# A change to a kernel

A Trainium2 kernel in Tile. Each change is traced through the code before it is run; then its result is given, and at the end why.

## The inputs

From the reference program:

~~~python
D_MODEL = 1024
BATCH = 1
SEQ = 256
DEPTH = 1
HEAD_DIM = 64
ROT_DIM = HEAD_DIM // 4
ROPE_THETA = 500000.0
NORM_EPS = 1e-6
NSA_HEADS = 8
NSA_KV_GROUPS = 2
NSA_GROUP_SIZE = NSA_HEADS // NSA_KV_GROUPS
CMP_BLOCK = 32
CMP_STRIDE = 16
SEL_BLOCK = 64
SEL_TOPN = 16
WINDOW = 512
NSA_Q_CHUNK = 32
MOBA_HEADS = 8
MOBA_BLOCK = 256
MOBA_TOPK = 3
MOBA_Q_CHUNK = 16
D_FF = 4 * D_MODEL
NSA_WIDTH = NSA_HEADS * HEAD_DIM
KV_WIDTH = NSA_KV_GROUPS * HEAD_DIM
MOBA_WIDTH = MOBA_HEADS * HEAD_DIM
OFF_KV = NSA_WIDTH
OFF_GN = OFF_KV + 6 * KV_WIDTH
OFF_M = OFF_GN + 3 * NSA_HEADS
OFF_GM = OFF_M + 3 * MOBA_WIDTH
IN_WIDTH = OFF_GM + 2 * D_MODEL
kernel_name = "hybrid_nsa_moba_gated_block"
_drawn_inputs = setup_inputs
def setup_inputs(seed: int = 0) -> dict:
    key = jax.random.key(seed)
    ks = jax.random.split(key, 17)
    f32 = jnp.float32
    def nrm(k, shape, fan_in):
        return jax.random.normal(k, shape, f32) * (fan_in ** -0.5)
    def gain(k, shape):
        return 1.0 + 0.01 * jax.random.normal(k, shape, f32)
    L = DEPTH
    return {
        "x": jax.random.normal(ks[0], (BATCH, SEQ, D_MODEL), f32),
        "norm1_g": gain(ks[1], (L, D_MODEL)),
        "w_in": nrm(ks[2], (L, D_MODEL, IN_WIDTH), D_MODEL),
        "cmp_pe_k": 0.02 * jax.random.normal(ks[3], (L, CMP_BLOCK, HEAD_DIM), f32),
        "cmp_pe_v": 0.02 * jax.random.normal(ks[4], (L, CMP_BLOCK, HEAD_DIM), f32),
        "cmp_k_w1": nrm(ks[5], (L, CMP_BLOCK * HEAD_DIM, HEAD_DIM), CMP_BLOCK * HEAD_DIM),
        "cmp_k_w2": nrm(ks[6], (L, HEAD_DIM, HEAD_DIM), HEAD_DIM),
        "cmp_v_w1": nrm(ks[7], (L, CMP_BLOCK * HEAD_DIM, HEAD_DIM), CMP_BLOCK * HEAD_DIM),
        "cmp_v_w2": nrm(ks[8], (L, HEAD_DIM, HEAD_DIM), HEAD_DIM),
        "w_up_nsa": nrm(ks[9], (L, NSA_WIDTH, D_MODEL), NSA_WIDTH),
        "w_up_moba": nrm(ks[10], (L, MOBA_WIDTH, D_MODEL), MOBA_WIDTH),
        "w_out": nrm(ks[11], (L, D_MODEL, D_MODEL), D_MODEL),
        "norm2_g": gain(ks[12], (L, D_MODEL)),
        "w_ff1": nrm(ks[13], (L, D_MODEL, D_FF), D_MODEL),
        "w_ff2": nrm(ks[14], (L, D_FF, D_MODEL), D_FF),
        "norm_f_g": gain(ks[15], (D_MODEL,)),
    }
def setup_inputs(seed=0):
    import zlib
    import numpy as np
    out = dict(_drawn_inputs(seed))
    spreads = {}
    factors = {'norm1_g': 8.0, 'cmp_pe_k': 24.138, 'cmp_pe_v': 64.0, 'norm2_g': 32.715, 'norm_f_g': 32.15}
    for name, (base, spread) in spreads.items():
        noise = np.random.default_rng([zlib.crc32(name.encode()), seed]).standard_normal(out[name].shape)
        drawn = base * np.exp(spread * noise) if base else spread * noise
        out[name] = __import__('jax').numpy.asarray(drawn.astype(out[name].dtype))
    for name, factor in factors.items():
        out[name] = (out[name] * factor).astype(out[name].dtype)
    return out
~~~

## The kernel

This version passes the check below. Parts that the changes do not touch are left out, as marked.

~~~python
from contextlib import ExitStack
import concourse.bass as bass
import concourse.tile as tile
from concourse import mybir
from concourse._compat import with_exitstack
from concourse.masks import make_identity
F32 = mybir.dt.float32
F32R = mybir.dt.float32r
AF = mybir.ActivationFunctionType
ALU = mybir.AluOpType
AX = mybir.AxisListType.X
NEG = -3.0e38
EPS = 1e-6
NCMP = 15
CHUNKS = (
    [(s, i, n) for i in range(2) for s, n in (("kva", 1536), ("kvb", 1632))]
    + [(s, i, 2048) for s in ("q", "qm", "km", "vm") for i in range(2)]
    + [("gm", i, 2048) for i in range(8)]
    + [("upn", i, 2048) for i in range(2)]
    + [("upm", i, 2048) for i in range(2)]
    + [("wout", i, 2048) for i in range(4)]
    + [("ff1", i, 2048) for i in range(16)]
    + [("ff2", i, 2048) for i in range(16)]
)
NCH = len(CHUNKS)
SEVEN = tuple(range(1, 12))
FOUR = (4, 6, 8, 10)
C_Q, C_QM, C_KM, C_VM, C_GM, C_UPN, C_UPM, C_WOUT, C_FF1, C_FF2 = (
    4, 6, 8, 10, 12, 20, 22, 24, 28, 44)
K_MASK, K_COS, K_SIN, K_CMP, K_BDK, K_BDV, K_IND, K_N = 0, 128, 160, 192, 222, 254, 382, 386
S_PE, S_W2, S_N = 0, 32, 288
@with_exitstack
def hybrid_layer(ctx: ExitStack, tc: tile.TileContext, firstd, gxd, w, w1c, small, const, gf, out):
    nc = tc.nc
    act, dve, pool, pe = nc.scalar, nc.vector, nc.gpsimd, nc.tensor
    PS = bass.MemoryType.PSUM
    wp = ctx.enter_context(tc.tile_pool(name="wp", bufs=3))
    dp = ctx.enter_context(tc.tile_pool(name="dp", bufs=1, space=bass.MemoryType.DRAM))
    cp = ctx.enter_context(tc.tile_pool(name="cp", bufs=1))
    ps = ctx.enter_context(tc.tile_pool(name="ps", bufs=1, space=PS))
    at_stack = ExitStack()
    ap_ = at_stack.enter_context(tc.tile_pool(name="att", bufs=1))
    early_stack = ExitStack()
    ps_e = early_stack.enter_context(tc.tile_pool(name="ps_e", bufs=1, space=PS))
    ctx.enter_context(tc.manual_schedule())
    def bank(tag, name):
        return ps.tile([128, 512], F32, name=name, tag=tag)
    turn = {"acc": ["acc0", "acc1"], "tp": ["tp", "yb"]}
    def next_bank(kind):
        t = turn[kind]
        t.append(t.pop(0))
        return bank(t[-1], kind)
    def acc_tile():
        return next_bank("acc")
    def tp_tile():
        return next_bank("tp")
    pools = {}
    def s_tile(x):
        if "s" not in pools:
            early_stack.close()
            pools["s"] = at_stack.enter_context(tc.tile_pool(name="ps_s", bufs=1, space=PS))
        return pools["s"].tile([128, 2, 512], F32, name="S" + "ab"[x])
    raw, hi, lo = {}, {}, {}
    def seven(c):
        return c >= C_FF2 and c - C_FF2 in SEVEN
    def raw_tile(c):
        raw[c] = wp.tile([128, 2048], F32, name="raw")
    def load_part(c, i, parts, m=1):
        sec, j, n = CHUNKS[c]
        n = 1536 if seven(c) else n
        a, b = i * n // parts, (i + m) * n // parts
        nc.sync.dma_start(raw[c][:, a:b], w[sec][j - (sec == "kva"), :, a:b])
    def load(c):
        if c < NCH:
            raw_tile(c)
            load_part(c, 0, 1)
    def split(c, part, parts=2, which=""):
# ... lines 78 to 80 left out
        if part == 0 and c not in hi:
            hi[c] = wp.tile([128, 2048], F32R, name="whi")
            lo[c] = wp.tile([128, 2048], F32R, name="wlo")
# ... lines 84 to 88 left out
        v = raw[c][:, a:b] if c else raw0[:, part]
        if which != "l":
            act.activation(hi[c][:, a:b], v, AF.Copy)
        if which != "h":
            dve.tensor_tensor(lo[c][:, a:b], v, hi[c][:, a:b].bitcast(F32),
                              op=ALU.subtract)
    zero = nc.const_aps.tensor(0.0, [128, 128], F32)
    warm = bank("yb", "yb")
    for _ in range(7):
        pe.matmul(warm[:, 0:128], zero, zero, start=True, stop=True, skip_group_check=True)
    VD, VS = {}, {}
    def v_blocks(i):
        return (w["ff2"][i].rearrange("p (a n) -> p a n", a=4),
                VD[i].rearrange("p (a n) -> p a n", n=512))
    def v_copy(i):
        VD[i] = dp.tile([128, 2048 if i in FOUR else 1536], F32, name=f"vd{i}")
        b, v = v_blocks(i)
        pool.dma_start(v[:, 0:2], b[:, 0:3:2, :])
        pool.dma_start(v[:, 2], b[:, 2, :])
    def v_add(i):
        b, v = v_blocks(i)
        pool.dma_start(v[:, 0:3], b[:, 3:4, :].to_broadcast([128, 3, 512]), accum_op=ALU.add)
        pool.dma_start(v[:, 2], b[:, 0, :], accum_op=ALU.add)
    def v_fourth(i):
        b, v = v_blocks(i)
        pool.dma_start(v[:, 3], v[:, 2])
        pool.dma_start(v[:, 3], b[:, 1, :], accum_op=ALU.add)
    def v_tile(i):
        if i not in VS:
            if "a" not in VS:
                VS["a"] = FB["p"].tile([128, 2048], F32, name="vv")
            VS[i] = gx[:, 16:] if SEVEN.index(i) % 2 else VS["a"]
        return VS[i]
    def v_load(i, a):
        s = slice(1024 * a, 1024 + (1024 if i in FOUR else 512) * a)
        nc.sync.dma_start(v_tile(i)[:, s], VD[i][:, s])
    ident = cp.tile([128, 128], F32, name="ident")
    make_identity(nc, ident)
    mhalf = cp.tile([128, 4], F32, name="mhalf")
    pool.memset(mhalf, -0.5)
    ones = cp.tile([128, 2], F32, name="ones")
    pool.memset(ones, 1.0)
    act.activation(mhalf[:, 2:4], mhalf[:, 0:2], AF.Exp)
    sm = ap_.tile([128, S_N], F32, name="sm")
    kc_ = ap_.tile([128, K_N], F32, name="kc")
    cp.tile([128, 40], F32, name="gap1")
    glr = ap_.tile([64, 2, 4, 32], F32, name="glr")
    kE = ap_.tile([128, 2, 16, 32], F32, name="kE")
    pcs = ap_.tile([128, 2, 4, 32], F32, name="pcs")
    pool.memset(glr, 0.0)
    pool.memset(kE, 0.0)
    pool.memset(pcs, 0.0)
    w1 = ap_.tile([128, 2, 16, 64], F32, name="w1", tag="w1")
    xsq = ap_.tile([128, 8, 256], F32, name="xsq", tag="early")
    gx = cp.tile([128, 16 + 2048], F32, name="gx")
    xT = gx[:, 16:].rearrange("p (k q) -> p k q", k=8)
    g0x = ap_.tile([128, 64 + 4 * 640], F32, name="g0x")
    x0, raw0 = (g0x[:, 16:16 + 2560].rearrange("p (k c) -> p k c", k=4)[:, :, a:b]
                for a, b in ((0, 256), (256, 640)))
    def load_x(c0, c1):
        nc.sync.dma_start(gx[:, c0:c1], gxd[:, c0:c1])
    def arrived(k, t):
        pool.tensor_copy(t[:, 0:2], x0[:, k, 0:2])
    def load_first(k):
        c0, c1 = (16 + 640 * k if k else 0), 16 + 640 * k + 640
        nc.sync.dma_start(g0x[:, c0:c1], firstd[:, c0:c1])
    raw_tile(1)
    for k in range(4):
        if k == 2:
            load_first(2)
            arrived(0, raw[1][:, 2 * 408:])
        elif k == 3:
            load_first(3)
            arrived(1, raw[1][:, 3 * 408:])
        else:
            load_first(k)
        load_part(1, k, 4)
    raw_tile(2)
    for i in range(2):
        o = 16 + 1024 + 512 * i
        if i == 0:
            arrived(2, gx[:, o:])
        load_x(o, o + 512)
        load_part(2, i, 2)
    nc.sync.dma_start(sm, small)
    nc.sync.dma_start(kc_, const)
    load(3)
    load(4)
    g1, g2 = g0x[:, 0:8], gx[:, 8:16]
    pe_sb = sm[:, S_PE:S_PE + 32].rearrange("p (s l) -> p s l", s=2)
    w2 = sm[0:64, S_W2:S_W2 + 256].rearrange("p (s c) -> p s c", s=2)
    cmask = kc_[:, K_MASK:K_MASK + 128]
    cos = kc_[:, K_COS:K_COS + 32].rearrange("p (t d) -> p t d", t=2)
    sin = kc_[:, K_SIN:K_SIN + 32].rearrange("p (t d) -> p t d", t=2)
    cmpm = kc_[:, K_CMP:K_CMP + 30].rearrange("p (t i) -> p t i", t=2)
    cp.tile([128, 104], F32, name="gap0")
    def act_pair(name, o):
        return (cp.tile([128, 2048 + e], F32R, name=name + n, tag="act" + n.upper())[:, o:o + 2048]
                .rearrange("p (k q) -> p k q", k=8) for n, e in (("h", 128), ("l", 16)))
    hTh, hTl = act_pair("hT", 16)
    def h_part(kt):
        x = x0[:, kt, :] if kt < 4 else xT[:, kt, :]
        if kt > 1:
            act.activation(hTh[:, kt, :], x, AF.Copy, scale=g1[:, kt:kt + 1])
        else:
            dve.tensor_scalar(hTh[:, kt, :], x, g1[:, kt:kt + 1], None, op0=ALU.mult)
        dve.scalar_tensor_tensor(hTl[:, kt, :], x, g1[:, kt:kt + 1],
                                 hTh[:, kt, :].bitcast(F32), op0=ALU.mult, op1=ALU.subtract)
    stat = cp.tile([128, 8], F32, name="stat")
    rstd = cp.tile([128, 2], F32, name="rstd")
    hrstd = stat[:, 4:6]
    def row_squares(i):
        a = slice(4 * i, 4 * i + 4)
        act.activation(xsq[:, a], xT[:, a] if i else x0, AF.Square)
    def row_sums(a, b, n):
        dve.tensor_tensor(xsq[:, a:a + n], xsq[:, a:a + n], xsq[:, b:b + n], op=ALU.add)
    def row_norm():
        tp = tp_tile()
        for t in range(2):
            mm(tp[:, 2 * t:2 * t + 2], xsq[:, 0, t * 128:(t + 1) * 128], ones, True, True)
        dve.tensor_scalar(stat[:, 0:2], tp[:, 0:4:2], 1.0 / 1024, EPS, op0=ALU.mult, op1=ALU.add)
        pool.tensor_tensor(rstd, stat[:, 0:2], mhalf[:, 0:2], op=ALU.pow)
        pool.tensor_scalar(hrstd, rstd, 0.5, None, op0=ALU.mult)
    ev = []
    def at(pos, f, *a):
        ev.append((pos, f, a))
    def run_slot(mms):
# ... lines 216 to 224 left out
        while j < len(es):
            es[j][1](*es[j][2])
            j += 1
    def mm(o, l, r, start, stop):
        pe.matmul(o, l, r, start=start, stop=stop, skip_group_check=True)
    def mm3(o, lh, ll, rh, rl, first, last):
        return [lambda: mm(o, lh, rh, first, False),
                lambda: mm(o, lh, rl, False, False),
                lambda: mm(o, ll, rh, False, last)]
    def xstat(c, n, accs, kts):
        r = []
# ... lines 236 to 239 left out
        if c < 2 or c == 3:
            for i, (x, y) in enumerate((((hTh, h), (hTl, h), (hTh, l)) * 4)):
                for t in range(2):
                    k = i // 3
                    r.append(lambda a=accs[t][:, :n], x=x[:, kts[k], t * 128:(t + 1) * 128],
                             y=y[:, k * n:(k + 1) * n], i=i: mm(a, x, y, i == 0 and c < 2, i == 11 and c == 3))
            return r
        for t, k in order:
            kt = kts[k]
            if True:
                lh, ll = (a[:, kt, t * 128:(t + 1) * 128] for a in (hTh, hTl))
                r += mm3(accs[t][:, :n], lh, ll, h[:, k * n:(k + 1) * n],
                         l[:, k * n:(k + 1) * n], kt == 0, kt == 7)
        return r
    def wstat(o, c, off, nk, ncol, ah, al, ks=None, first=0, last=None):
        r = []
        last = nk - 1 if last is None else last
        for k in (range(nk) if ks is None else ks):
            a = k * ncol + off
            r += mm3(o, hi[c][:, a:a + 128], lo[c][:, a:a + 128], ah[:, k, :], al[:, k, :],
                     k == first, k == last)
        return r
    def split_events(c, hs, ls):
        for i in range(2):
            at(hs[i], split, c + 2, i, 2, "h")
        for i in range(2):
            if ls[i] <= 1:
                at(ls[i], split, c + 2, i, 2, "l")
        if ls[1] <= 1 and not seven(c + 2) and not seven(c + 1):
            at(max(ls) + 0.05, load, c + 5)
    def std_events(c):
        if 9 <= c < 20 and c % 2:
            split_events(c, (0.0, 0.06), (0.09, 0.46))
        elif 9 <= c < 20:
            split_events(c, (0.0, 0.45), (0.3, 0.8))
        else:
            split_events(c, (0.0, 0.45), (0.3, 0.46))
    kva = ap_.tile([128, 2, 128], F32, name="kva", tag="kva")
    kcd = ap_.tile([128, 2, 4, 2, 64], F32, name="kcd")
    kvb = ap_.tile([128, 2, 408], F32, name="kvb")
    vm = ap_.tile([128, 2, 512], F32, name="vm")
    tm = {"kva": kva, "kvb": kvb, "vm": vm}
    def evac_tm(sec, t, acc, n):
        if sec == "kcd":
            act.activation(kcd[:, t], acc[:, 0:256].rearrange("p (a d) -> p a d", a=4)[:, :, None, :]
                           .to_broadcast([128, 4, 2, 64]), AF.Copy, scale=rstd[:, t:t + 1])
            return
        if sec == "kva":
            acc = acc[:, 256:384]
        act.activation(tm[sec][:, t, :], acc[:, :n], AF.Copy, scale=rstd[:, t:t + 1])
    def rope(z, nh):
        v = z.rearrange("p t (h d) -> p t h d", d=64)
        b = lambda a: a[:, :, None, :].to_broadcast([128, 2, nh, a.shape[-1]])
        ta = ap_.tile([128, 8, 16], F32, name="ropa")[:, :nh, :]
        tb = ap_.tile([128, 8, 16], F32, name="ropb")[:, :nh, :]
        for t in range(2):
            bb = lambda a: a[:, t, None, :].to_broadcast([128, nh, a.shape[-1]])
            dve.tensor_tensor(ta, v[:, t, :, 0:16], bb(cos), op=ALU.mult)
            dve.tensor_tensor(tb[:, :, 0:8], v[:, t, :, 8:16], bb(sin[:, :, 0:8]), op=ALU.mult)
            dve.tensor_tensor(tb[:, :, 8:16], v[:, t, :, 0:8], bb(sin[:, :, 8:16]), op=ALU.mult)
            dve.tensor_tensor(v[:, t, :, 0:16], ta, tb, op=ALU.add)
    def transp_heads(src, dst, i, q=True):
        tp = tp_tile()
        for j in range(2):
            for t in range(2):
                pe.transpose(tp[:, j * 256 + t * 128:j * 256 + t * 128 + 128],
                             src[:, t, (2 * i + j) * 128:(2 * i + j + 1) * 128], ident)
        v = tp.rearrange("p (a q) -> p a q", a=2)
        ps = slice(2 * i, 2 * i + 2)
        if not isinstance(dst, tuple):
            act.activation(dst[:, ps, :], v, AF.Copy)
            return
        split_evac(v, tuple(d[:, ps, :] for d in dst), q)
    def split_evac(v, dst, q):
        first, h, l = dst
        w = v[:, :, 128:256] if q else v
        act.activation(h, w, AF.Copy)
        act.activation(first, v[:, :, 0:128], AF.Copy)
        dve.tensor_tensor(l, w, h.bitcast(F32), op=ALU.subtract)
    def qk_tiles(name, n, q):
        m = 128 if q else 256
        return (ap_.tile([128, n, 128], F32, name=name + "0"),
                ap_.tile([128, n, m], F32R, name=name + "h"),
                ap_.tile([128, n, m], F32R, name=name + "l"))
    def transp_k(src, dst):
        tp = tp_tile()
        for t in range(2):
            pe.transpose(tp[:, t * 128:(t + 1) * 128], src[:, t, :], ident)
        split_evac(tp[:, None, 0:256], dst, False)
    hid = ap_.tile([128, 64], F32, name="hid")
    bdk = ap_.tile([128, 32], F32, name="bdk")
    bdv = ap_.tile([128, 4, 128], F32, name="bdv")
    pcT = ap_.tile([128, 256], F32, name="pcT")
    gl = ap_.tile([64, 3, 64], F32, name="gl")
    gates = (ap_.tile([128, 56], F32, name="gates")[:, 0:48]
             .rearrange("p (b q t h) -> p b q t h", b=3, q=4, t=2))
    U = {}
    def cmp_gather(s):
        tp = tp_tile()
        for g in range(2):
            for t in range(2):
                pe.transpose(tp[:, g * 256 + t * 128:g * 256 + t * 128 + 128],
                             kcd[:, t, 2 * s + g].rearrange("p a d -> p (a d)"), ident)
        for l2 in range(2):
            p0 = l2 * 64
            v = tp[p0:p0 + 64].rearrange("p (g i l m) -> p g l i m", g=2, l=8, m=2)
            for lh in range(2):
                ls = slice(lh * 8, (lh + 1) * 8)
                o = kE[p0:p0 + 64, s, ls, 0:30].rearrange("p l (g i) -> p g l i", g=2)
                dve.tensor_tensor(
                    o, v[:, :, :, lh:lh + 15, l2],
                    pe_sb[p0:p0 + 64, s, None, ls, None].to_broadcast([64, 2, 8, 15]),
                    op=ALU.add)
    def cmp_mlp1():
        tp = tp_tile()
        for l in range(16):
            for s in range(2):
                g = 32 * (2 * (l % 2) + s)
                mm(tp[g:g + 32, 0:64], kE[:, s, l, :], w1[:, s, l, :], l < 2, l >= 14)
        act.activation(hid, tp[:, 0:64], AF.Copy)
    def cmp_gelu():
        tp = tp_tile()
        for i in range(2):
            mm(tp[0:64, 0:64], hid, ident[:, 64 * i:64 * i + 64], i == 0, i == 1)
        act.activation(gl[:, 0], tp[0:64, 0:64], AF.Copy)
        dve.tensor_tensor(gl[:, 1], gl[:, 0], gl[:, 0], op=ALU.mult)
        dve.tensor_scalar(gl[:, 1], gl[:, 1], 0.044715, 1.0, op0=ALU.mult, op1=ALU.add)
        dve.tensor_tensor(gl[:, 1], gl[:, 1], gl[:, 0], op=ALU.mult)
        act.activation(gl[:, 2], gl[:, 1], AF.Tanh, scale=0.7978845608028654)
    def cmp_gelu_end():
        for s in range(2):
            a, b = (gl[:, i, None, 32 * s:32 * s + 30].to_broadcast([64, 4, 30]) for i in (2, 0))
            dve.scalar_tensor_tensor(glr[:, s, :, 0:30], a, 1.0, b, op0=ALU.add, op1=ALU.mult)
    def cmp_mlp2():
        tk = tp_tile()
        mm(tk[:, 0:32], w2[:, 0, :], glr[:, 0, 0, :], True, True)
        dve.tensor_tensor(bdk, tk[:, 0:32], kc_[:, K_BDK:K_BDK + 32], op=ALU.mult)
        tv = tp_tile()
        mm(tv[:, 0:128], glr[:, 1].rearrange("k p c -> k (p c)"), w2[:, 1, :], True, True)
        for p in range(4):
            dve.scalar_tensor_tensor(bdv[:, p, :], tv[:, 0:128], kc_[:, K_IND + p:K_IND + p + 1],
                                     kc_[:, K_BDV:K_BDV + 128], op0=ALU.mult, op1=ALU.mult)
    def gate_evac():
        for t in range(2):
            g = kvb[:, t, 384:408].rearrange("p (b q h) -> p b q h", b=3, q=4)
            act.activation(gates[:, :, :, t, :], g, AF.Tanh, scale=0.5)
        f = gates.rearrange("p b q t h -> p (b q t h)")
        dve.tensor_scalar(f, f, 1.0, 0.5, op0=ALU.add, op1=ALU.mult)
    qT = ap_.tile([128, 4, 256], F32, name="qT")
    qrT, qmT, kmT = (qk_tiles(n, 4, n != "km") for n in ("qr", "qm", "km"))
    ksT, kwT = (qk_tiles(n, 1, False) for n in ("ks", "kw"))
    st4 = ap_.tile([128, 128], F32, name="st4")[:, 0:64].rearrange("p (a b) -> p a b", a=4)
    def cmp_scores():
        tp = tp_tile()
        for p in range(4):
            mm(tp[32 * p:32 * p + 32, 0:256], bdk, qT[:, p, :], True, True)
        U["sT"] = ap_.tile([128, 256], F32, name="sT", tag="kva")
        act.activation(U["sT"], tp[:, 0:256], AF.Copy)
    def cmp_softmax():
        tp = tp_tile()
        for t in range(2):
            pe.transpose(tp[:, t * 128:(t + 1) * 128], U["sT"][:, t * 128:(t + 1) * 128], ident)
        s4 = tp[:, 0:256].rearrange("q (t p c) -> q t p c", t=2, p=4)[:, :, :, 0:30]
        heads = lambda a: a.rearrange("q p (h i) -> q p h i", h=2)
        for t in range(2):
            dve.tensor_tensor(heads(pcs[:, t, :, 0:30]), heads(s4[:, t]),
                              cmpm[:, t, None, None, :].to_broadcast([128, 4, 2, NCMP]), op=ALU.add)
        s = pcs.rearrange("q t p c -> q (t p) c")[:, :, 0:30].rearrange("q a (h i) -> q a h i", h=2)
        col = lambda i: st4[:, i].rearrange("q (a h) -> q a h", h=2)
        row = lambda i: col(i)[:, :, :, None].to_broadcast([128, 8, 2, NCMP])
        dve.tensor_reduce(col(0), s, op=ALU.max, axis=AX)
        dve.tensor_scalar(st4[:, 0], st4[:, 0], -1.0e30, None, op0=ALU.max)
        dve.tensor_tensor(s, s, row(0), op=ALU.subtract)
        act.activation(s, s, AF.Exp, scale=0.125)
        dve.tensor_reduce(col(1), s, op=ALU.add, axis=AX)
        dve.tensor_scalar(st4[:, 1], st4[:, 1], 1.0e-30, None, op0=ALU.max)
        dve.reciprocal(st4[:, 2], st4[:, 1])
        dve.tensor_tensor(st4[:, 3].rearrange("q (t p h) -> q t p h", t=2, p=4),
                          st4[:, 2].rearrange("q (t p h) -> q t p h", t=2, p=4),
                          gates[:, 0].rearrange("q p t h -> q t p h"), op=ALU.mult)
        dve.tensor_tensor(s, s, row(3), op=ALU.mult)
    def cmp_probs_t():
        tp = tp_tile()
        for t in range(2):
            pe.transpose(tp[:, t * 128:(t + 1) * 128], pcs[:, t].rearrange("q p c -> q (p c)"),
                         ident)
        act.activation(pcT, tp[:, 0:256], AF.Copy)
    yTh = {m: ap_.tile([128, 4, 256], F32R, name=f"yTh{m}") for m in "nm"}
    yTl = {m: ap_.tile([128, 4, 256], F32R, name=f"yTl{m}") for m in "nm"}
    PAIRS = [[("n", p, 1), ("n", p, 2)] for p in range(4)] + [
        [("m", p, 0), ("m", p + 1, 0)] for p in (0, 2)]
    def d_scores(d):
        S = [s_tile(x) for x in range(2)]
        rows = [slice(j * 64, (j + 1) * 64) for j in range(2)]
        late = []
        for x, (kind, p, b) in enumerate(PAIRS[d]):
            qs = qrT if kind == "n" else qmT
            kk, kp = (ksT if b == 1 else kwT, 0) if kind == "n" else (kmT, p)
            for i, (a, b_) in enumerate(((1, 1), (1, 2), (2, 1))):
                for j, r in enumerate(rows):
                    mm(S[x][:, j, 128:384], qs[a][r, p, :], kk[b_][r, kp, :], i == 0, i == 2)
            late += [(S[x][:, j, 0:128], qs[0][r, p, :], kk[0][r, kp, :])
                     for j, r in enumerate(rows)]
        for o, l, r in late:
            mm(o, l, r, True, True)
        U[d] = {"S": S, "P": ap_.tile([128, 4, 384], F32, name="P"),
                "st": ap_.tile([128, 4, 8], F32, name="ust", bufs=2)}
    def d_max(d):
        S, st = U[d]["S"], U[d]["st"]
        for x in range(2):
            v = S[x].rearrange("p j (a b) -> p j a b", a=4)[:, :, 0:3:2, :]
            dve.tensor_tensor(v, v, cmask[:, None, None, :].to_broadcast([128, 2, 2, 128]),
                              op=ALU.add)
            dve.tensor_reduce(st[:, 0, 2 * x:2 * x + 2], S[x][:, :, 0:128], op=ALU.max, axis=AX)
            dve.tensor_reduce(st[:, 0, 4 + 2 * x:6 + 2 * x], S[x][:, :, 128:384], op=ALU.max,
                              axis=AX)
            v = st.rearrange("p a (t x j) -> p a t x j", t=2, x=2)
            dve.tensor_scalar(v[:, 1, :, x], v[:, 0, :, x], -0.125, None, op0=ALU.mult)
    def d_exp(d, x):
        S, st, P = U[d]["S"], U[d]["st"], U[d]["P"]
        for t, a, b in ((0, 0, 128), (1, 128, 384)):
            for j in range(2):
                i = t * 4 + 2 * x + j
                act.activation(P[:, 2 * x + j, a:b], S[x][:, j, a:b], AF.Exp, scale=0.125,
                               bias=st[:, 1, i:i + 1], accum_out=st[:, 2, i:i + 1])
    def d_norm(d):
        st, P = U[d]["st"], U[d]["P"]
        dve.tensor_scalar(st[:, 2], st[:, 2], 1.0e-30, None, op0=ALU.max)
        dve.reciprocal(st[:, 3], st[:, 2])
        kind, p, _ = PAIRS[d][0]
        if kind == "n":
            v = st[:, 3].rearrange("p (t x h) -> p x t h", t=2, x=2)
            for x in range(2):
                dve.tensor_tensor(v[:, x], v[:, x], gates[:, 1 + x, p], op=ALU.mult)
        for t, a, c in ((0, 0, 128), (1, 128, 384)):
            v = P[:, :, a:c]
            dve.tensor_tensor(v, v, st[:, 3, 4 * t:4 * t + 4, None].to_broadcast([128, 4, c - a]),
                              op=ALU.mult)
    def d_trans(d):
        S, P = U[d]["S"], U[d]["P"]
        kind, p, _ = PAIRS[d][0]
        PT = ap_.tile([128, 4, 384], F32, name="PT")
        U[d]["PT"] = PT
        for x in range(2):
            for j in range(2):
                for c in (0, 128, 256):
                    pe.transpose(S[x][:, j, c:c + 128], P[:, 2 * x + j, c:c + 128], ident)
        act.activation(PT[:, 0:2], S[0][:, :, 0:384], AF.Copy)
        dve.tensor_copy(PT[:, 2:4], S[1][:, :, 0:384])
        if d == 0:
            U["y"] = bank("yb", "yb").rearrange("p (a q) -> p a q", a=2)
        if kind == "n":
            mm(U["y"][:, p % 2], bdv[:, p, :], pcT, True, False)
    def d_pv(d):
        PT = U[d]["PT"]
        for x, (kind, p, b) in enumerate(PAIRS[d]):
            y = U["y"][:, p % 2]
            for t, n0 in ((0, 0), (1, 128)):
                for j in range(2):
                    if kind == "n":
                        v = kvb[:, t, b * 128 + j * 64:b * 128 + (j + 1) * 64]
                    else:
                        v = vm[:, t, (2 * p + j) * 64:(2 * p + j + 1) * 64]
                    rhs = PT[:, 2 * x + j, 0:256] if t == 0 else PT[:, 2 * x + j, 256:384]
                    mm(y[j * 64:(j + 1) * 64, n0:256], v, rhs, kind == "m" and t == 0,
                       t == 1 and (kind == "m" or b == 2))
    def d_yevac(d):
        kind, p, _ = PAIRS[d][0]
        n = 1 if kind == "n" else 2
        y = U["y"][:, p % 2:p % 2 + n]
        h, l = yTh[kind][:, p:p + n, :], yTl[kind][:, p:p + n, :]
        act.activation(h, y, AF.Copy)
        dve.tensor_tensor(l, y, h.bitcast(F32), op=ALU.subtract)
    def v_events(c):
        for j, i in enumerate(SEVEN):
            if c == 7 + 16 * j // (len(SEVEN) - 1):
                at(0.2, v_copy, i)
                at(0.7, v_add, i)
    def unit_events(s):
        d = (s - 9) // 2
        if not 9 <= s <= 21:
            return
        if s % 2 == 0:
            at(0.1, d_norm, d)
            at(0.78, d_trans, d)
            return
        if d < 6:
            at(0.1, d_scores, d)
        if d > 0:
            at(0.1, d_pv, d - 1)
        if d < 6:
            at(0.11, d_max, d)
            at(0.2 if s > 12 else 0.5, d_exp, d, 0)
            at(0.22 if s > 12 else 0.52, d_exp, d, 1)
        if d > 0:
            at(0.12, d_yevac, d - 1)
    first = [acc_tile(), acc_tile()]
    second = [ps_e.tile([128, 512], F32, name=f"kvbacc{t}") for t in range(2)]
    for kt in range(4):
        h_part(kt)
# ... lines 540 to 575 left out
                at(0.7, split, 5, k, 2, "h")
        accs = (first, second)[c % 2]
        run_slot(xstat(c, (384, 408)[c % 2], accs, range(2 * c - 2 * (c % 2), 2 * c - 2 * (c % 2) + 4)))
    groups = [("q", C_Q, 512), ("qm", C_QM, 512), ("km", C_KM, 512), ("vm", C_VM, 512)]
    for sec, c0, n in groups:
        if sec in ("q", "qm", "km"):
            tm[sec] = ap_.tile([128, 2, 512], F32, name="qtm", bufs=2)
        if sec == "q":
            accs = [ps_e.tile([128, 512], F32, name=f"{sec}acc{t}") for t in range(2)]
        else:
            accs = [acc_tile(), acc_tile()]
        for i in range(2):
            c = c0 + i
            if c == 4:
                for t in range(2):
                    at(0.0, evac_tm, "kvb", t, second[t], 408)
                at(0.02, cmp_gather, 0)
                at(0.19, cmp_gather, 1)
                at(0.1, split, 5, 0, 2, "l")
                at(0.2, rope, kva, 2)
                at(0.3, split, 5, 1, 2, "l")
                at(0.35, load, 8)
                split_events(c, (0.5, 0.55), (0.8, 0.9))
                at(0.85, cmp_mlp1)
            else:
                std_events(c)
            unit_events(c)
            v_events(c)
            if c == 5:
                at(0.05, gate_evac)
                at(0.1, transp_k, kva, ksT)
                at(0.11, cmp_gelu)
                at(0.12, rope, kvb[:, :, 0:128], 2)
                at(0.13, cmp_gelu_end)
                at(1.0, cmp_mlp2)
            if c == 6:
                at(0.6, load_x, 0, 16 + 1024)
                at(0.35, transp_k, kvb[:, :, 0:128], kwT)
                at(0.68, transp_heads, tm["q"], qT, 0)
                at(0.68, transp_heads, tm["q"], qT, 1)
                at(0.7, rope, tm["q"], 8)
            if c == 7:
                at(0.1, cmp_scores)
                at(0.3, cmp_softmax)
                at(0.55, transp_heads, tm["q"], qrT, 0)
                at(0.55, transp_heads, tm["q"], qrT, 1)
            if c == 8:
                at(0.35, cmp_probs_t)
                at(0.3, rope, tm["qm"], 8)
            if c == 9:
                at(0.45, transp_heads, tm["qm"], qmT, 0)
                at(0.45, transp_heads, tm["qm"], qmT, 1)
            if c == 10:
                at(0.5, rope, tm["km"], 8)
            if c == 11:
                turn["tp"] = ["tp"]
                at(0.02, transp_heads, tm["km"], kmT, 0, False)
                at(0.42, transp_heads, tm["km"], kmT, 1, False)
            if i == 1:
                at(0.49, evac_tm, sec, 0, accs[0], n)
                at(1.0, evac_tm, sec, 1, accs[1], n)
            run_slot(xstat(c, n, accs, range(4 * i, 4 * i + 4)))
    sgs = [ap_.tile([128, 2, 1024], F32, name="sga", tag="early"),
           ap_.tile([128, 2, 1024], F32, name="sgb", tag="w1")]
    def gm_evac(g, t, acc):
        act.activation(sgs[g // 2][:, t, (g % 2) * 512:(g % 2 + 1) * 512], acc, AF.Tanh,
                       scale=hrstd[:, t:t + 1])
    prev = []
    turn["acc"].insert(0, "tp")
    for g in range(4):
        accs = [acc_tile(), acc_tile()]
        for i in range(2):
            c = C_GM + 2 * g + i
            std_events(c)
            unit_events(c)
            v_events(c)
            for f, a in prev:
                at(0.02, f, *a)
            prev = []
            if i == 1:
                at(0.5, gm_evac, g, 0, accs[0])
            run_slot(xstat(c, 512, accs, range(4 * i, 4 * i + 4)))
        prev = [(gm_evac, (g, 1, accs[1]))]
    mxh, mxl = act_pair("mx", 0)
    def upn_evac(t, i, acc):
        v = sgs[0][:, t, i * 512:(i + 1) * 512]
        dve.scalar_tensor_tensor(v, v, 1.0, acc, op0=ALU.add, op1=ALU.mult)
    def upm_evac(t, i, acc, parts=1):
        n = 512 // parts
        for a in range(0, 512, n):
            va, vb = (s[:, t, i * 512 + a:i * 512 + a + n] for s in sgs)
            dve.scalar_tensor_tensor(vb, vb, 1.0, acc[:, a:a + n], op0=ALU.add, op1=ALU.mult)
            dve.tensor_tensor(va, va, vb, op=ALU.add)
    def mix_slices(t, i):
        return (slice(4 * i, 4 * i + 4), slice(t * 128, (t + 1) * 128))
    def mix_t(t, i, tp):
        for j in range(4):
            pe.transpose(tp[:, j * 128:(j + 1) * 128],
                         sgs[0][:, t, (4 * i + j) * 128:(4 * i + j + 1) * 128], ident)
        k, q = mix_slices(t, i)
        U["mx", t, i] = tp.rearrange("p (j q) -> p j q", j=4)
        act.activation(mxh[:, k, q], U["mx", t, i], AF.Copy, scale=0.5)
    def mix_l(t, i):
        k, q = mix_slices(t, i)
        dve.scalar_tensor_tensor(mxl[:, k, q], U["mx", t, i], 0.5, mxh[:, k, q].bitcast(F32),
                                 op0=ALU.mult, op1=ALU.subtract)
    for sec, c0, kind, evac in (("upn", C_UPN, "n", upn_evac), ("upm", C_UPM, "m", upm_evac)):
        for i in range(2):
# ... lines 684 to 696 left out
            for t in range(2):
                for k in range(4):
                    lh, ll = (a[kind][:, k, t * 128:(t + 1) * 128] for a in (yTh, yTl))
                    mms += mm3(accs[t], lh, ll, hi[c][:, k * 512:(k + 1) * 512],
                               lo[c][:, k * 512:(k + 1) * 512], k == 0, k == 3)
            if c == C_UPM:
# ... lines 703 to 709 left out
            prev = [(evac, (1, i, accs[1]))]
    def two_blocks(c, ah, al, late=8, kinds=False):
        if late < 8:
            outs = [acc_tile()[:, 0:256] for _ in range(2)]
# ... lines 714 to 724 left out
        if kinds:
            for w, x, end in ((hi, ah, 8), (lo, ah, 8), (hi, al, 7)):
                for m in range(2):
                    for k in range(late, 8):
                        mms.append(lambda o=outs[m], w=w[c][:, k * 256 + m * 128:k * 256 + m * 128 + 128],
                                   x=x[:, k, :], z=k == end: mm(o, w, x, False, z))
        return mms, outs, whole
    x1T = xT
    FB = {}
    def open_ff():
        at_stack.close()
        FB["p"] = ctx.enter_context(tc.tile_pool(name="ff", bufs=1))
        FB["o"] = ctx.enter_context(tc.tile_pool(name="ps_o", bufs=1, space=PS))
        p = FB["p"]
        p.tile([128, 48], F32, name="gap")
        for n in "hl":
            FB["h2" + n] = (p.tile([128, 2176 if n == "h" else 2096], F32R, name="h2" + n, tag="h2" + n)[:, 48:2096]
                            .rearrange("p (k q) -> p k q", k=8))
        p.tile([128, 80], F32, name="gap2")
        FB["sqh"] = p.tile([128, 32, 256], F32R, name="sqh")
        FB["sql"] = p.tile([128, 32, 256], F32R, name="sql")
        FB["x1"] = p.tile([128, 2, 1024], F32, name="x1")
        FB["scr"] = p.tile([128, 512], F32, name="fscr")
        FB["fst"] = p.tile([128, 24], F32, name="fst")
    def wout_evac(i, outs, ms=(0, 1)):
        for m in ms:
            k = 2 * i + m
            dve.tensor_tensor(x1T[:, k, :], xT[:, k, :], outs[m], op=ALU.add)
        for m in ms:
            k = 2 * i + m
            act.activation(FB["h2h"][:, k, :], x1T[:, k, :], AF.Copy, scale=g2[:, k:k + 1])
        for m in ms:
            k = 2 * i + m
            dve.scalar_tensor_tensor(FB["h2l"][:, k, :], x1T[:, k, :], g2[:, k:k + 1],
                                     FB["h2h"][:, k, :].bitcast(F32), op0=ALU.mult,
                                     op1=ALU.subtract)
    def lo_late(pos, c):
        for k in range(2):
            at(pos, split, c + 2, k, 2, "l")
        at(pos + 0.01, load, c + 5)
    def x1_rows(k2s, tiles):
        for k2, tp in zip(k2s, tiles):
            v = tp.rearrange("p (t d) -> p t d", t=2)
            for t in range(2):
                for m in range(2):
                    pe.transpose(v[:, t, m * 128:(m + 1) * 128],
                                 x1T[:, 2 * k2 + m, t * 128:(t + 1) * 128], ident)
            act.activation(FB["x1"][:, :, k2 * 256:(k2 + 1) * 256], v, AF.Copy)
    for i in range(4):
        c = C_WOUT + i
# ... lines 775 to 797 left out
    SS, TT = {}, {}
    def s_tiles(i, n):
        return [FB["sq" + n][:, 2 * i, 128:256]] + [
            SS[i, n][:, 128 * a:128 * a + 128] for a in range(3)]
    def s_sums(i, r):
        if not SS:
            FB["p"].tile([128, 40], F32, name="gap3")
            for n, e in (("h", 128), ("l", 16)):
                SS[n] = cp.tile([128, 2048 + e], F32R, name="s" + n, tag="act" + n.upper())
                SS[n + "x"] = FB["p"].tile([128, 384 * (len(SEVEN) - 5)], F32R, name="sx" + n)
        j = SEVEN.index(i)
        for n in "hl":
            SS[i, n] = (SS[n][:, 16 + 384 * j:400 + 384 * j] if j < 5 else
                        SS[n + "x"][:, 384 * (j - 5):384 * (j - 4)])
        S = [FB["scr"][:, 128 * a:128 * a + 128] for a in range(4)]
        A = [[r[:, k, 128 * t:128 * t + 128] for k in range(2)] for t in range(2)]
        for o, x, y, op in ((0, A[1][0], A[1][1], ALU.subtract), (2, A[0][0], A[1][0], ALU.subtract),
                            (1, S[0], A[0][0], ALU.subtract), (3, A[0][1], S[1], ALU.add)):
            dve.tensor_tensor(S[o], x, y, op=op)
    def s_split(i):
        for h, l, v in ((s_tiles(i, "h")[0], s_tiles(i, "l")[0], FB["scr"][:, 0:128]),
                        (SS[i, "h"], SS[i, "l"], FB["scr"][:, 128:512])):
            act.activation(h, v, AF.Copy)
            dve.tensor_tensor(l, v, h.bitcast(F32), op=ALU.subtract)
    def t_sums(c):
        v = VS[c - C_FF2]
        dve.tensor_tensor(v[:, 1536:2048], raw[c][:, 512:1024], v[:, 1024:1536], op=ALU.add)
    def t_hi(c, a):
        if not TT:
            for n in "hl":
                TT[n] = FB["p"].tile([128, 2176 if n == "h" else 2096], F32R, name="t" + n, tag="h2" + n)[:, 0:2048]
        v = slice(1024 * a, 1024 * a + 1024)
        act.activation(TT["h"][:, v], VS[c - C_FF2][:, v], AF.Copy)
    def t_lo(c, a):
        v = slice(1024 * a, 1024 * a + 1024)
        dve.tensor_tensor(TT["l"][:, v], VS[c - C_FF2][:, v], TT["h"][:, v].bitcast(F32),
                          op=ALU.subtract)
    def ff1_evac(i, outs, whole):
        r = FB["p"].tile([128, 2, 256], F32, name="ur", bufs=2)
# ... lines 837 to 844 left out
        act.activation(rf, rf, AF.Square)
        dve.tensor_tensor(l, rf, h.bitcast(F32), op=ALU.subtract)
        if i in SEVEN:
            s_sums(i, r)
    def rstd2(t):
        fst = FB["fst"]
        act.activation(gx[:, 16:1040], FB["x1"][:, t, :], AF.Square, accum_out=fst[:, t:t + 1])
        if t == 0:
            return
        dve.tensor_scalar(fst[:, 2:4], fst[:, 0:2], 1.0 / 1024, EPS, op0=ALU.mult, op1=ALU.add)
        dve.reciprocal(fst[:, 4:6], fst[:, 2:4])
    for i in range(16):
# ... lines 857 to 868 left out
        if i == 15:
            at(0.2, x1_rows, range(4), [FB["o"].tile([128, 512], F32, name=f"o{t}_{a}")
# ... lines 871 to 877 left out
    PARTS = {0: [(0, 0, 512), (0, 512, 512)], 1: [(1, 0, 512), (1, 512, 512)]}
    LAST = [(1, 512, 256), (1, 768, 256)]
    ops = {p: FB["o"].tile([128, 512], F32, name=f"o{p[0]}_{p[1]}") for p in PARTS[0] + PARTS[1]}
# ... lines 881 to 883 left out
    PP = {"C11": ops[PARTS[0][0]], "C12": ops[PARTS[0][1]], "C21": ops[PARTS[1][0]]}
    xo = x1
    xg = gx[:, 16:].rearrange("p (t d) -> p t d", t=2)
    def ff2_mms(i, p):
        c = C_FF2 + i
        t, c0, n = p
        r = []
        for k in range(2):
            kt = 2 * i + k
            lh, ll = (FB[a][:, kt, t * 128:(t + 1) * 128] for a in ("sqh", "sql"))
            a = k * 1024 + c0
            r += mm3(ops[p][:, 0:n], lh, ll, hi[c][:, a:a + n], lo[c][:, a:a + n],
                     kt == (28 if p == LAST[1] else 0),
                     kt == (27 if p == PARTS[1][1] else 31))
        return r
    def seven_mms(i):
        c = C_FF2 + i
        sq = lambda t, k: tuple(FB[a][:, 2 * i + k, t * 128:(t + 1) * 128] for a in ("sqh", "sql"))
        S = list(zip(*(s_tiles(i, n) for n in "hl")))
        B = [tuple(w[c][:, 512 * a:512 * a + 512] for w in (hi, lo)) for a in range(4)]
        T = [tuple(TT[n][:, 512 * a:512 * a + 512] for n in "hl") for a in range(4)]
        r = []
        for name, a, b in (("P1", sq(0, 0), B[0]), ("C11", sq(0, 1), B[1]), ("C12", S[3], B[2]),
                           ("P5", S[0], T[0]), ("P7", S[2], T[1]), ("P6", S[1], T[2]),
                           ("C21", sq(1, 1), T[3])):
            own = name[0] == "P"
            r += mm3(PP[name], *a, *b, own and i == SEVEN[0], own and i == SEVEN[-1])
        return r
    UU = {}
    def seven_sum(t):
        add = lambda o, v, r: dve.scalar_tensor_tensor(o, v, r, o, op0=ALU.mult, op1=ALU.add)
        s1 = scr[:, 0:512]
        if t == 0:
            UU[2], UU[3] = (FB["p"].tile([128, 2, 256], F32, name="ur", bufs=2)
                            .rearrange("p a q -> p (a q)") for _ in range(2))
            act.activation(s1, PP["P1"], AF.Copy)
            dve.tensor_tensor(UU[2], PP["P6"], s1, op=ALU.add)
            dve.tensor_tensor(UU[3], PP["P7"], UU[2], op=ALU.add)
            dve.tensor_tensor(UU[2], PP["P5"], UU[2], op=ALU.subtract)
            add(x1[:, 0, 0:512], s1, fst[:, 4:5])
            add(x1[:, 0, 512:1024], UU[2], fst[:, 4:5])
        else:
            add(x1[:, 1, 0:512], UU[3], fst[:, 5:6])
            dve.tensor_tensor(UU[3], PP["P5"], UU[3], op=ALU.subtract)
            add(x1[:, 1, 512:1024], UU[3], fst[:, 5:6])
    def final_a(p, j):
# ... lines 930 to 944 left out
    def row_sum(t, j):
        st = fst[:, 8 + 6 * t:14 + 6 * t]
        dve.tensor_tensor(st[:, 3:4], st[:, j:j + 1], st[:, 3:4], op=ALU.add)
    def final_b(t):
# ... lines 949 to 954 left out
        for a, b, eng in ((0, 640, 0), (640, 1024, 1)):
            v = xg[:, t, a:b]
            if eng:
                act.activation(v, v, AF.Copy, scale=st[:, 5:6])
            else:
                dve.tensor_scalar(v, v, st[:, 5:6], None, op0=ALU.mult)
            (nc.scalar if eng else nc.sync).dma_start(rows[:, a:b], v)
    def first_part():
        dve.scalar_tensor_tensor(xo[:, 1, 768:1024], whole[:, 256:512], fst[:, 5:6],
                                 x1[:, 1, 768:1024], op0=ALU.mult, op1=ALU.add)
# ... lines 965 to 1023 left out
def _blocks(a, rows, cols):
    R, C = a.shape
    a = a.reshape(R // rows, rows // 128, 128, C // cols, cols)
    a = a.transpose(3, 0, 2, 1, 4)
    return a.reshape(-1, 128, rows // 128 * cols)
# ... lines 1029 to 1085 left out
def kernel(**inputs):
    import numpy as np
    import concourse.bacc as bacc
    from concourse.bass_utils import run_bass_kernel_spmd
    nc = bacc.Bacc("TRN2", target_bir_lowering=False, num_devices=1,
                   dynamic_dma_scratch_size=4096)
    w, w1, small, con, gf, gx, first = _layout(np, inputs)
    arrays = {}
    def ext(name, a):
        arrays[f"in_{name}_dram"] = a
        return nc.dram_tensor(f"in_{name}_dram", a.shape, F32, kind="ExternalInput").ap()
    aps = {k: ext(k, v) for k, v in w.items()}
    args = [ext("first", first), ext("gx", gx), aps, ext("w1", w1), ext("small", small), ext("const", con), ext("gf", gf)]
    out = nc.dram_tensor("out_0_dram", (256, 1024), F32, kind="ExternalOutput").ap()
# ... lines 1100 to 1104 left out
~~~

## The check

Each version is built for the chip and then run in the instruction-level simulator with its race detector on. The run must end, and the outputs must be finite and agree with the reference within bounds. A version can fail by a data race, a semaphore race, a deadlock, NaN or inf, wrong values, a read of memory that it has not written, or a refusal by the build. The simulator fills memory that was never written with NaN and refuses most reads of bytes that still belong to an earlier tile. Tile gives a tile its slot at its first write; tiles of one tag take their slots in the order in which the code first writes them, while other ready work may be reordered; a deadlock over slots is found when the kernel is built.

## Change 1, to the kernel above

~~~diff
--- before.py
+++ after.py
@@ -329,7 +329,8 @@
     hid = ap_.tile([128, 64], F32, name="hid")
     bdk = ap_.tile([128, 32], F32, name="bdk")
     bdv = ap_.tile([128, 4, 128], F32, name="bdv")
-    pcT = ap_.tile([128, 256], F32, name="pcT")
+    bdvh, bdvl = (ap_.tile([128, 4, 128], F32R, name="bdv" + n) for n in "hl")
+    pcTh, pcTl = (ap_.tile([128, 256], F32R, name="pcT" + n) for n in "hl")
     gl = ap_.tile([64, 3, 64], F32, name="gl")
     gates = (ap_.tile([128, 56], F32, name="gates")[:, 0:48]
              .rearrange("p (b q t h) -> p b q t h", b=3, q=4, t=2))
@@ -423,7 +424,11 @@
         for t in range(2):
             pe.transpose(tp[:, t * 128:(t + 1) * 128], pcs[:, t].rearrange("q p c -> q (p c)"),
                          ident)
-        act.activation(pcT, tp[:, 0:256], AF.Copy)
+        act.activation(pcTh, tp[:, 0:256], AF.Copy)
+        dve.tensor_tensor(pcTl, tp[:, 0:256], pcTh.bitcast(F32), op=ALU.subtract)
+    def cmp_values():
+        act.activation(bdvh, bdv, AF.Copy)
+        dve.tensor_tensor(bdvl, bdv, bdvh.bitcast(F32), op=ALU.subtract)
     yTh = {m: ap_.tile([128, 4, 256], F32R, name=f"yTh{m}") for m in "nm"}
     yTl = {m: ap_.tile([128, 4, 256], F32R, name=f"yTl{m}") for m in "nm"}
     PAIRS = [[("n", p, 1), ("n", p, 2)] for p in range(4)] + [
@@ -489,7 +494,8 @@
         if d == 0:
             U["y"] = bank("yb", "yb").rearrange("p (a q) -> p a q", a=2)
         if kind == "n":
-            mm(U["y"][:, p % 2], bdv[:, p, :], pcT, True, False)
+            for m in mm3(U["y"][:, p % 2], bdvh[:, p, :], bdvl[:, p, :], pcTh, pcTl, True, False):
+                m()
     def d_pv(d):
         PT = U[d]["PT"]
         for x, (kind, p, b) in enumerate(PAIRS[d]):
@@ -620,6 +626,7 @@
                 at(0.55, transp_heads, tm["q"], qrT, 0)
                 at(0.55, transp_heads, tm["q"], qrT, 1)
             if c == 8:
+                at(0.2, cmp_values)
                 at(0.35, cmp_probs_t)
                 at(0.3, rope, tm["qm"], 8)
             if c == 9:
~~~

### Trace

1. The diff, hunk by hunk.
 - Hunk 1: `pcT` (F32 [128,256]) is removed from pool `att`. `bdvh`, `bdvl` (F32R [128,4,128], tags `bdvh`, `bdvl`) and `pcTh`, `pcTl` (F32R [128,256]) are added. `bdv` stays.
 - Hunk 2: `cmp_probs_t` writes `pcTh` by ScalarE and `pcTl` by VectorE from the `tp` bank. A new `cmp_values` splits `bdv` into `bdvh` and `bdvl`.
 - Hunk 3: `d_trans` replaces one fp32 matmul into `U["y"][:, p % 2]` (bank `yb`) by the three of `mm3`.
 - Hunk 4: `at(0.2, cmp_values)` is added in slot c == 8.

2. Hunk 1, size of the growth. Each `bdvh`/`bdvl` takes 4*128*4 = 2048 bytes per partition, so the two take 4096. `pcTh` and `pcTl` take 1024 each against the single 1024 of `pcT`. Net growth is 5120 bytes. Names and tags differ, so no slot is shared with another tile. Question: does pool `att` have 5120 bytes to spare beside `wp` and `cp`, which are open at the same time?

3. `wp` and `cp`, bytes per partition.
 - `wp`, bufs=3: `raw`, `whi`, `wlo` of 2048*4 = 8192 each, so 9*8192 = 73728.
 - `cp`: ident 512, mhalf 16, ones 8, gap1 160, gx 2064*4 = 8256, gap0 416, actH 2176*4 = 8704, actL 2064*4 = 8256, stat 32, rstd 8. Sum 26368.
 - `dp` is DRAM and `ps`, `ps_e`, `ps_s` are PSUM, so they do not count.

4. `att` before the change, with bufs=1 unless noted.
 - sm 1152, kc 1544, glr 1024, kE 4096, pcs 1024: 8840.
 - tag `w1` 8192 (with `sgb`), tag `early` 8192 (with `sga`), g0x 2624*4 = 10496: 35720.
 - tag `kva` 1024 (with `sT`), kcd 4096, kvb 3264, vm 4096: 48200.
 - ropa 512, ropb 512, hid 256, bdk 128, bdv 2048, pcT 1024: 52680.
 - gl 768, gates 224, qT 4096: 57768.
 - qr 3*2048 = 6144, qm 6144, km 2048+4096+4096 = 10240: 80296.
 - ks 512+1024+1024 = 2560, kw 2560, st4 512: 85928.
 - yTh 2*4096 and yTl 2*4096: 102312.
 - P 4*384*4 = 6144, ust 2*128 = 256, PT 6144: 114856.
 - qtm, bufs=2, 2*4096 = 8192: 123048.
 Total before: 73728 + 26368 + 123048 = 223144.

5. The limit. The Trainium skill's SBUF page gives 224 KiB active per partition on trn2, with the SWDGE descriptor scratch taken out of it, by default 16 KiB. The kernel shrinks that with `dynamic_dma_scratch_size=4096`. That leaves 229376 - 4096 = 225280, and the version before the change fits with 2136 bytes free. After the change the printed tiles need 223144 + 5120 = 228264, which is 2984 over. Left-out lines could only hold further tiles of these pools, not remove printed ones.

6. Test of the limit by the second phase, which the passing code also allocates. `open_ff` closes `att` and opens `ff`.
 - gap 192, h2h 8704, h2l 8384, gap2 320, sqh 32768, sql 32768, x1 8192, scr 2048, fst 96: 93472.
 - gap3 160; sxh and sxl, 384*(11-5)*4 = 9216 each: 112064.
 - vv 8192 and ur 2*2048: 124352.
 With `wp` and `cp` that is 224448, below 225280 by 832. Both phases of the passing code therefore lie just under 225280, which agrees with the limit in step 5. A limit with the 16 KiB default, about 208 KiB, would have refused the passing code.

7. Could slots be recovered inside `att`? A tag holds bufs slots for the life of its pool, and without `offset=` tags share nothing between them. `at_stack.close()` comes only in `open_ff`, after the last read of `bdvh`. Leaving out the unwritten gap1 and gap0 (576 bytes) still gives 227688, over 225280 by 2408. Padding of small tiles would only raise the sum. The suspicion does not close: the pool does not fit.

8. Hunk 2, order and legality. `bdv` is written in `cmp_mlp2` at c == 5, position 1.0, for p = 0..3, covering [128,4,128]. `cmp_values` runs in slot 8, so every byte read has been written. `act.activation(bdvh, bdv, AF.Copy)` writes F32R in SBUF, and VectorE then reads `bdv` and `bdvh.bitcast(F32)`, both SBUF, with two full 128-partition inputs starting in quadrant 0. In `cmp_probs_t`, `pcTl` has one PSUM input (`tp[:, 0:256]`) and one SBUF input, within the one-PSUM-input rule of the skill's PSUM page. ScalarE and VectorE both read that bank, but VectorE needs `pcTh`, which ScalarE writes first, so the data dependency orders them. `tp` has all 256 columns written by two transposes.

9. Hunk 3, values. `mm3(..., True, False)` issues hi*hi with start True, then hi*lo and lo*hi with start False and stop False. The first clears the bits in bank `yb` and the other two add over the same 256 columns. The dropped lo*lo term is tiny. `d_pv` follows with start False for kind "n", as with the single matmul.

10. Clearing across halves of that bank: `d_trans(0)` in slot 10 opens columns of p % 2 = 0, `d_pv(0)` finishes them in slot 11, and `d_trans(1)` in slot 12 opens p % 2 = 1. The start of d = 1 clears only bits of a group already finished, and data stay. Middle trip d = 2, slot 14, rewrites half 0 after `d_yevac(0)` at slot 11. Last "n" trip is d = 3, slot 16. `d_yevac(1)` reads at 13 and `d_yevac(2)` at 15, before those starts. This closes.

11. Hunk 4, readers: first matmul read of `bdvh`, `pcTh` is `d_trans(0)` at slot 10, position 0.78, after slot 8's 0.2 and 0.35. All four "n" trips, p = 0..3, index inside [128,4,128]. `run_slot` is partly left out, but the slot order itself puts 8 before 10.

12. Weighing: arithmetic, order and PSUM grouping hold. The one fault is space: 228264 bytes for `wp`, `cp` and `att` against 225280, over on every schedule and met when the memory is laid out, before anything runs. The remaining doubt is the exact reserve behind `dynamic_dma_scratch_size=4096`; with no reserve at all the sum would fit by 1112 bytes. The forecast is a refusal by the build for lack of SBUF.

Verdict before the run: the build refuses it (chance of passing: 9 in 100).

### Result

The version was refused by the build.

~~~text
ValueError: Not enough space for pool "att" with 125.1875 kb per partition, max_allocated=0 in MemoryType.SB. There was 122.03125 kb per partition left
  Pool allocated at kernel.py:42
  line 1108, in kernel: hybrid_layer(tc, *args, out)
~~~

## Trying a fix

Step 12, on the sums of steps 4 and 5, found this: pool "att" wants 125.1875 kb, 128192 bytes, and 122.03125 kb, 124960 bytes, remain, so hunk 1's net 5120 bytes overshoot by 3232. `kcd`, last read in slot 4, can lend its 4096 bytes.

~~~diff
--- before.py
+++ after.py
@@ -276,5 +276,5 @@
             split_events(c, (0.0, 0.45), (0.3, 0.46))
     kva = ap_.tile([128, 2, 128], F32, name="kva", tag="kva")
-    kcd = ap_.tile([128, 2, 4, 2, 64], F32, name="kcd")
+    kcd = ap_.tile([128, 2, 4, 2, 64], F32, name="kcd", tag="kcd")
     kvb = ap_.tile([128, 2, 408], F32, name="kvb")
     vm = ap_.tile([128, 2, 512], F32, name="vm")
@@ -330,5 +330,4 @@
     bdk = ap_.tile([128, 32], F32, name="bdk")
     bdv = ap_.tile([128, 4, 128], F32, name="bdv")
-    bdvh, bdvl = (ap_.tile([128, 4, 128], F32R, name="bdv" + n) for n in "hl")
     pcTh, pcTl = (ap_.tile([128, 256], F32R, name="pcT" + n) for n in "hl")
     gl = ap_.tile([64, 3, 64], F32, name="gl")
@@ -428,6 +427,8 @@
         dve.tensor_tensor(pcTl, tp[:, 0:256], pcTh.bitcast(F32), op=ALU.subtract)
     def cmp_values():
-        act.activation(bdvh, bdv, AF.Copy)
-        dve.tensor_tensor(bdvl, bdv, bdvh.bitcast(F32), op=ALU.subtract)
+        bv = ap_.tile([128, 2, 4, 128], F32R, name="bdvs", tag="kcd")
+        U["bv"] = bv
+        act.activation(bv[:, 0], bdv, AF.Copy)
+        dve.tensor_tensor(bv[:, 1], bdv, bv[:, 0].bitcast(F32), op=ALU.subtract)
     yTh = {m: ap_.tile([128, 4, 256], F32R, name=f"yTh{m}") for m in "nm"}
     yTl = {m: ap_.tile([128, 4, 256], F32R, name=f"yTl{m}") for m in "nm"}
@@ -495,5 +496,6 @@
             U["y"] = bank("yb", "yb").rearrange("p (a q) -> p a q", a=2)
         if kind == "n":
-            for m in mm3(U["y"][:, p % 2], bdvh[:, p, :], bdvl[:, p, :], pcTh, pcTl, True, False):
+            bv = U["bv"]
+            for m in mm3(U["y"][:, p % 2], bv[:, 0, p, :], bv[:, 1, p, :], pcTh, pcTl, True, False):
                 m()
     def d_pv(d):
~~~

The pair now fills exactly the 4096 bytes of `kcd`, so "att" falls to 124096 bytes, 864 under the 124960 left. Its first write, in slot 8, follows both `cmp_gather` calls of slot 4, the last printed reads of `kcd`, so the slot wait can end. The remaining risks are a left-out later reader of `kcd` and a numeric or ordering fault that the refusal hid; the split repeats a pattern already used, so both look small. Chance of passing: 88 in 100.

The patched version passed the check.

The run confirms that `att` now fits and that the split gives values within bounds; the patched version was not run on a chip. The patch cures the fault for the check and keeps the whole change. It gives up a slot of its own for the `bdv` halves: their first write waits for the last use of `kcd`. That `kcd` has no later reader in left-out lines was likely, not shown. By the printed lines `qT`, also 4096 bytes and last read by `cmp_scores` in slot 7, could have lent its slot.

## Why change 1 failed

The rule that decides the case comes from how the pools are laid out: every tag of an open pool holds its slots until the pool closes, and the open pools share one partition's bytes.

Before the change `att` needed 123072 bytes, so 1888 were spare. The `pcT` pair's growth of 1024 would have fitted by itself; the 4096 of the `bdv` split would not.

On a chip. The build refuses this version, so no program exists and nothing reaches a chip.

The trace in hindsight. Steps 2 to 5, 7 and 12 found the fault, with sums slightly too low.

Step 4's "kc 1544" and "123048" omit padding: 1544 rounds up to 1568 at 32 bytes, giving 123072, which with the growth is exactly what the message asks for.

Step 5's "2136 bytes free" and "2984 over" are 1888 and 3232. In step 3 `mhalf`, `ones` and `rstd` round up by 64, so "26368" is likely 26432. On step 5's limit of 225280, a further 160 bytes are then held by something not printed. Steps 6, 7 and 12 carry the same low sums: step 6's "832" is 608 for the printed tiles of `ff`, step 7's "2408" is 2656, and step 12's "228264" and "1112", with those 160 bytes counted, are 228512 and 864.

Step 7 asked whether slots could be recovered inside `att` and weighed only the tags as they stood. The patched version recovers one by giving a new tile the tag of a dead one.

The refusal settles step 12's doubt about the reserve. Steps 8 to 11 named no second fault, and the patched version passes with that split and order. Step 11 leaned on the left-out `run_slot`.

To carry over. When a change adds tiles to a pool whose kernel sits near the SBUF limit, add up every tag with its padding before reading the arithmetic. Also look for a tag whose last use precedes the new tile's first write: sharing it adds nothing where the new tile is no larger than the slot, and only the difference, once for each of the tag's bufs slots, where it is larger.
